# A change to a kernel

A Trainium2 kernel in raw Bass. Each change is traced through the code before it is run; then its result is given, and at the end why.

## The inputs

From the reference program:

~~~python
D_MODEL = 2048
BATCH = 1
SEQ = 256
DEPTH = 2
CHUNK = 64
N_MIXERS = 2
Q_BLOCK = 128
MLA_HEADS = 16
QK_NOPE = 128
QK_ROPE = 64
V_HEAD = 128
Q_LORA = 512
KV_LORA = 512
ROPE_THETA = 10000.0
MLA_QK = QK_NOPE + QK_ROPE
MLA_WIDTH = MLA_HEADS * V_HEAD
MLA_IN = Q_LORA + KV_LORA + QK_ROPE + MLA_WIDTH
ML_HEADS = 8
ML_QK = 128
ML_V = 256
ML_QK_WIDTH = ML_HEADS * ML_QK
ML_WIDTH = ML_HEADS * ML_V
CONV_W = 4
ML_IN = 2 * ML_QK_WIDTH + 2 * ML_WIDTH + 2 * ML_HEADS + ML_WIDTH
ALPHA = (2 * DEPTH) ** 0.25
BETA = (8 * DEPTH) ** -0.25
EPS = 1e-6
DEPTH_2 = 1
HEAD_DIM = 128
N_HEADS_A = D_MODEL // 256
N_KV_A = max(1, N_HEADS_A // 4)
N_HEADS_B = D_MODEL // 256
GRID_W = 64
NA_ROWS = 8
NA_COLS = 16
ROPE_AXIS_DIM = HEAD_DIM // 2
D_FF = -(-(8 * D_MODEL) // (3 * 256)) * 256
NORM_EPS = 1e-6
D_IN = sum(IN_SPLITS)
_drawn_inputs = setup_inputs
def setup_inputs(seed=0):
    out = dict(first_inputs(seed))
    for name, value in second_inputs(seed + 1).items():
        if name != "x":
            out[name + "_2"] = value
    return out
def setup_inputs(seed=0):
    import zlib
    import numpy as np
    out = dict(_drawn_inputs(seed))
    spreads = {}
    factors = {'mla_q_norm': 8.0,
     'mla_kv_norm': 8.0,
     'ml_conv_b': 8.0,
     'ml_head_norm': 8.0,
     'b_ada_2': 3.21,
     'norm1_w_2': 8.0,
     'q_norm_w_2': 8.0,
     'k_norm_w_2': 8.0,
     'nat_rpb_2': 8.0,
     'norm2_w_2': 3.644}
    for name, (base, spread) in spreads.items():
        noise = np.random.default_rng([zlib.crc32(name.encode()), seed]).standard_normal(out[name].shape)
        drawn = base * np.exp(spread * noise) if base else spread * noise
        out[name] = __import__('jax').numpy.asarray(drawn.astype(out[name].dtype))
    for name, factor in factors.items():
        out[name] = (out[name] * factor).astype(out[name].dtype)
    return out
~~~

## The kernel

This version passes the check below. Parts that the changes do not touch are left out, as marked.

~~~python
from contextlib import ExitStack
import concourse.bass as bass
from concourse import mybir
import numpy as np
ALU = mybir.AluOpType
ACT = mybir.ActivationFunctionType
AX_X = mybir.AxisListType.X
F32 = mybir.dt.float32
F32R = mybir.dt.float32r
I32 = mybir.dt.int32
P = 128
SEQ = 256
TOK = SEQ // P
D = 2048
KD = D // P
COLS = 1024
HALF = 512
RING = 4
# ... lines 19 to 23 left out
ML_H, ML_QK, ML_V = 8, 128, 256
ML_SCALE = float(ML_QK) ** -0.5
TAPS = 4
N_A, N_KV, HD = 8, 2, 128
GRID_W, NA_COLS, REL_R, REL_C = 64, 16, 6, 31
# ... lines 29 to 33 left out
for _name, _n in (("q_norm", 4), ("kv_norm", 4), ("ln_w0", 16), ("ln_b0", 16), ("head_norm", 16), ("conv_w", 64),
                  ("conv_b", 16), ("norm1", 16), ("norm2", 16), ("c", 16)):
# ... lines 36 to 38 left out
for _name, _n in (("ident", 128), ("inv_freq", 32), ("causal", 256), ("window", 64), ("toeplitz", 191),
                  ("cos", 128), ("sin", 128), ("select", 1024)):
# ... lines 41 to 49 left out
B_CONV = B_MO + 32
B_VOZ = B_CONV + 32
B_LO = B_VOZ + 96
# ... lines 53 to 55 left out
B_KB = B_QB + 16
B_VB = B_KB + 16
B_MERGE = B_VB + 16
B_WO = B_MERGE + 96
B_FFN = B_WO + 32
B_DOWN = B_FFN + 16 * FFN_PASSES
# ... lines 62 to 69 stand in the diff
GROUP = {}
LAST_IN_GROUP = {}
FREED = {}
SPLIT_BASE = {}
_total = {"act": 0, "dve": 0, "split": 0, "taps": 0, "product": 0}
_group, _last = 1, {0: None, 1: None}
for _entry in TURN_PLAN:
    _name, _who = _entry.split(":")
    _name, _, _at = _name.partition("@")
# ... lines 79 to 82 left out
    SPLIT_BASE[_name] = _total[_kind]
    _total[_kind] += int(_who[len(_kind):] or 1)
    FREED[_name] = (_kind, _total[_kind])
LAST_BLOCK = {"c": B_Z, "z0": B_Z + 16, "z1": B_QN, "qn0": B_QN + 4, "qn1": B_QR, "qr": B_KN, "kn0": B_KN + 4,
              "kn1": B_V, "v0": B_V + 4, "v1": B_MO, "mo0": B_MO + 16, "mo1": B_CONV, "mlq": B_CONV + 16,
              "mlk": B_VOZ, "lo0": B_LO + 16, "lo1": B_QA, "qa": B_KVA, "kva": B_QB, "qb": B_KB, "kb": B_VB,
              "vb": B_MERGE, "wo0": B_WO + 16, "wo1": B_FFN, "down0": B_DOWN + KF, "down1": B_DOWN + 2 * KF}
for _n, _name in enumerate(("mv0", "mv1", "mo_0", "mo_1", "mz0", "mz1")):
    LAST_BLOCK[_name] = B_VOZ + 16 * (_n + 1)
for _name, _end in (("ga0", 16), ("ga1", 32), ("gb0", 48), ("gb1", 64), ("oa0", 72), ("ob0", 80), ("oa1", 88),
                    ("ob1", 96)):
# ... lines 94 to 107 stand in the diff
for _name, _n in ADA_BESIDE.items():
    ADA_FIRST[_name] = sum(ADA_BESIDE[_m] for _m in ADA_FIRST)
N_UNITS = sum(ADA_BESIDE.values()) // KD
def two_block_kernel(nc, positions, x, xT, pack, const, gate_b, qk_norm, rpbT, mla_w_in, mla_w_qb, mla_w_kvb,
                     mla_w_out, ml_w_in, ml_w_out, ln_w, ln_b, w_ada, b_ada, w_in, w_oa, w_ob, w_out, w_gate, w_up,
                     w_down, final_w, out):
    K = 1024
    BASE = 16512
    with ExitStack() as ctx:
        def at(name, kb, shape, dt=F32):
            return nc.alloc_sbuf_tensor_at(name, shape, dt, offset=BASE + int(kb * K))
        def sem(name):
            return ctx.enter_context(nc.semaphore(name))
        raw = at("raw", 0, [P, RING, COLS])
        hi = at("hi", 16, [P, RING, COLS], F32R)
        lo = at("lo", 32, [P, RING, COLS], F32R)
        XH = at("XH", 48, [P, KD, SEQ], F32R)
        XL = at("XL", 64, [P, KD, SEQ], F32R)
# ... lines 126 to 152 left out
        qkT = at("qkT", 144, [P, ML_H, 2, SEQ])
        h_tok = at("h_tok", 144, [P, ML_H, TOK, ML_V])
        mv = at("mv", 160, [P, TOK, ML_H, ML_V + 1])
        conv_tmp = at("conv_tmp", 177, [P, 8, SEQ])
        oz = at("oz", 176.5, [P, TOK, D])
        z_tmp = at("z_tmp", 136, [P, TOK, COLS])
        decay = at("decay", 192.5, [P, 2, 384])
        select = at("select", 195.5, [8, ML_H, P])
# ... lines 161 to 186 left out
        ident = at("ident", 204, [P, P])
# ... lines 188 to 192 left out
        st = at("st", 206.25, [P, TOK, 4, 6])
        mvar = at("mvar", 206.4375, [P, TOK, 2])
        ss = at("ss", 206.46875, [P, 32])
        ra = at("ra", 206.59375, [P, 32])
        ry = at("ry", 206.71875, [P, 32])
# ... lines 198 to 215 left out
        gi = at("gi", 129, [8, SEQ])
        gf = at("gf", 130, [8, SEQ])
        ge = at("ge", 131, [8, SEQ])
        gF = at("gF", 132, [8, SEQ])
        gM = at("gM", 133, [8, SEQ])
        causal = at("causal", 134, [P, SEQ])
        G_col = at("G_col", 135, [P, TOK, ML_H])
        E_col = at("E_col", 135.0625, [P, TOK, ML_H])
        dens = at("dens", 135.125, [P, 16])
        dinv = at("dinv", 135.1875, [P, 16])
# ... lines 226 to 234 left out
        ps = ctx.enter_context(nc.psum_tensor("ps", [P, 8 * HALF], F32))
        w_landed = [sem(f"w_landed{i}") for i in range(RING)]
        hi_ready, lo_ready = sem("hi_ready"), sem("lo_ready")
        block_done = sem("block_done")
        tiles_turned = sem("tiles_turned")
        turn_done = sem("turn_done")
        tile_split = sem("tile_split")
        taps_done = sem("taps_done")
        product_done = sem("product_done")
        freed_sem = {"act": sem("act_freed"), "dve": sem("dve_freed"), "split": tile_split, "taps": taps_done,
                     "product": product_done}
        ada_landed = [sem(f"ada_landed{i}") for i in range(RING)]
        ada_used = sem("ada_used")
        acc_zero = sem("acc_zero")
        bias_landed = [sem(f"bias_landed{i}") for i in range(4)]
        s_dve, s_act = sem("s_dve"), sem("s_act")
        events = {}
        def ev(name):
            if name not in events:
                events[name] = sem("e_" + name)
            return events[name]
        def att_sems(tag):
# ... lines 257 to 264 stand in the diff
        def complete(name):
            if name in BANKS_BEFORE:
                return tiles_turned, BANKS_BEFORE[name] + 4
            return (block_done, LAST_BLOCK[name]) if name in LAST_BLOCK else (turn_done, TURN_COUNT[name])
        def grp(name):
            return GROUP[name] * 4 * HALF
        def T(name, tok, w=COLS):
# ... lines 272 to 282 left out
        flat = "p a b -> p (a b)"
        block = ctx.enter_context(nc.Block())
        @block.sync
        def _(sp):
            def rows(w, k):
                return w[bass.ds(k * P, P), :] if not isinstance(k, int) else w[k * P:(k + 1) * P, :]
            def stream(n0, nb, source):
                first = 0
                if n0 == 0:
                    for j in range(RING):
                        dst, src = source(j, j)
                        sp.dma_start(dst, src).then_inc(w_landed[j], 16)
                    first = 1
                with sp.Fori(first, nb // RING) as g:
                    for j in range(RING):
                        dst, src = source(RING * g + j, j)
                        sp.wait_ge(lo_ready, n0 + RING * g + j - RING + 1)
                        sp.dma_start(dst, src).then_inc(w_landed[j], 16)
            def plain(w, c0):
                return lambda k, j: (raw[:, j, :], rows(w, k)[:, c0:c0 + COLS])
            def head_cols(w, per, h0, nh, off, width):
                def source(k, j):
                    src = rows(w, k).rearrange("p (h e) -> p h e", e=per)[:, h0:h0 + nh, off:off + width]
# ... lines 306 to 332 left out
            def two_rows(k, j):
                src = pairs[k] if isinstance(k, int) else pairs[bass.ds(k, 1), :, :, :].rearrange("b p a n -> (b p) a n")
# ... lines 335 to 362 left out
        def _(pool):
# ... lines 364 to 370 left out
            def ada_units(u0, u1):
# ... lines 372 to 378 left out
                if u0 == 0:
# ... lines 380 to 382 left out
                    u0 = 1
# ... lines 384 to 386 left out
            def init_acc(i, acc, b0, n, zeroed):
                nc.gpsimd.memset(acc, 0.0).then_inc(acc_zero, 1)
                pool.wait_ge(acc_zero, zeroed)
                pool.dma_start(acc[0:1, :], b_ada[0:1, b0:b0 + n]).then_inc(bias_landed[i], 16)
# ... lines 391 to 406 left out
            for half in range(2):
                load("small2", small_raw[:, :, 32 * half:32 * half + 8],
                     ml_w_in[0][:, 6144 + 8 * half:6152 + 8 * half].rearrange("(k p) n -> p k n", p=P))
            init_acc(1, acc_g[:, :], 2 * D, D, 2)
            ada_units(5, 7)
            pool.wait_ge(*complete("gates"))
            for half in range(2):
                load("gate_bias", gate_bias[32 * half:32 * half + 8, :], gate_b[8 * half:8 * half + 8, :])
# ... lines 415 to 421 stand in the diff
            load("tables2", sin2[:, :, :].rearrange(flat), cst("sin"))
            load("tables2", qkn[:, 0, :], qk_norm[0:1, :].partition_broadcast(P))
            load("tables2", qkn[:, 1, :], qk_norm[1:2, :].partition_broadcast(P))
            load("toep", toep[:, :], cst("toeplitz"))
            load("window", window[:, :], cst("window"))
            nc.gpsimd.memset(rel[:, :, :], 0.0).then_inc(ev("rel_zero"), 1)
# ... lines 428 to 431 left out
            pool.wait_ge(*complete("ada1"))
            init_acc(2, acc_s[:, :, :].rearrange(flat), 3 * D, 2 * D, 3)
            pool.wait_ge(*complete("g1"))
# ... lines 435 to 439 left out
        def _(act):
            own = [0]
            def link(ins):
                own[0] += 1
                ins.then_inc(s_act, 1)
                act.wait_ge(s_act, own[0])
            def hi_block(n, j, count):
# ... lines 447 to 449 left out
                nc.scalar.copy(hi[:, j, :], raw[:, j, :]).then_inc(hi_ready, 1)
            def first4(n0):
                for j in range(RING):
                    hi_block(n0 + j, j, landed(n0 + j, j))
            def rest(n0, nb):
                c0 = landed(n0, 0)
# ... lines 456 to 463 stand in the diff
                return grp(name)
            def bank_turned(name, n):
                act.wait_ge(tiles_turned, BANKS_BEFORE[name] + n + 1)
            def each_tok(name, dst, func=None, scale=1.0, width=COLS, src=lambda ap: ap):
                turn(name)
                for tok in range(TOK):
                    if func is not None:
                        ins = nc.scalar.activation(dst(tok), src(T(name, tok, width)), func)
                    elif scale != 1.0:
                        ins = nc.scalar.mul(dst(tok), src(T(name, tok, width)), scale)
                    else:
                        ins = nc.scalar.copy(dst(tok), src(T(name, tok, width)))
                ins.then_inc(freed_sem["act"], 1)
            def whole(name, dst, scale=1.0, width=4 * HALF):
                g = turn(name)
                src = ps[:, g:g + width]
                (nc.scalar.mul(dst, src, scale) if scale != 1.0 else nc.scalar.copy(dst, src)) \
                    .then_inc(freed_sem["act"], 1)
            def operand_full(names, event, gain, shift):
                for n, name in enumerate(names):
                    g = grp(name)
                    for k in range(8):
                        kk = 8 * n + k
                        if k % 2 == 0:
                            bank_turned(name, k // 2)
                        if kk >= 4 and kk % 2 == 0:
                            act.wait_ge(tile_split, SPLIT_BASE[names[0]] + kk // 2 - 1)
# ... lines 491 to 495 left out
            def half_squares(q, event, scratch):
                for tok in range(TOK):
                    act.wait_ge(ev(event), 2 * q + tok + 1)
                    nc.scalar.activation(scratch(tok, q), X[:, tok, q * COLS:(q + 1) * COLS], ACT.Square,
                                         accum_out=ss[:, 2 * q + tok:2 * q + tok + 1]).then_inc(ev("x_squares"), 1)
            def rms_tile(n, squares):
                act.wait_ge(ev("x_squares"), squares)
                act.wait_ge(ev("rms"), n)
                nc.scalar.mul(h_norm[:, 1, :], X[:, 1, :], ry[:, 1:2]).then_inc(ev("h_normed"), 1)
# ... lines 505 to 584 left out
            for q, name in enumerate(("mlq", "mlk")):
# ... lines 586 to 592 left out
                for k in range(8):
                    act.wait_ge(taps_done, 8 * q + k + 1)
                    nc.scalar.activation(qkT[:, k, q, :], conv_tmp[:, k, :], ACT.Silu).then_inc(ev("qk"), 1)
# ... lines 596 to 601 left out
            def v_out(name, q):
                each_tok(name, lambda t: mv[:, t, 4 * q:4 * q + 4, 0:ML_V],
                         src=lambda ap: ap.rearrange("p (h e) -> p h e", e=ML_V))
# ... lines 605 to 607 left out
            nc.scalar.activation(ge[:, :], ge[:, :], ACT.Ln, bias=1.0).then_inc(ev("log1p"), 1)
            rest(B_VOZ + 16, 16)
            act.wait_ge(ev("stabiliser"), 1)
            nc.scalar.activation(gF[:, :], gF[:, :], ACT.Exp, scale=-1.0).then_inc(ev("exp_m"), 1)
            first4(B_VOZ + 32)
            v_out("mv1", 1)
            rest(B_VOZ + 32, 16)
            first4(B_VOZ + 48)
            each_tok("mo_0", lambda t: oz[:, t, 0:COLS], ACT.Sigmoid)
# ... lines 617 to 635 stand in the diff
                        if u >= 4:
# ... lines 637 to 648 stand in the diff
            nc.scalar.copy(toep_r[:, :], toep[:, :]).then_inc(ev("toep_r"), 1)
            act.wait_ge(ev("rel"), 64)
            nc.scalar.copy(rel_parts[:, :, :], rel[:, :, :]).then_inc(ev("rel_hi"), 1)
            rest(B_LO + 16, 16)
            first4(B_QA)
            for name, kc0, kc1 in (("biasa", 0, 40), ("biasb", 40, GRID_W)):
                g = turn(name)
# ... lines 656 to 660 left out
                ins.then_inc(freed_sem["act"], 1)
# ... lines 662 to 667 left out
            act.wait_ge(freed_sem["dve"], FREED["ada1"][1])
# ... lines 669 to 689 left out
            for n, (name, sig) in enumerate((("ga0", sig_a), ("ga1", sig_a), ("gb0", sig_b), ("gb1", sig_b))):
                first4(B_MERGE + 16 * (n + 1))
                c0 = n % 2 * COLS
# ... lines 693 to 698 left out
            for name in ("mTa", "mTb"):
                g = grp(name)
                for k in range(4):
                    k0 = (8 if name == "mTb" else 0) + 2 * k
# ... lines 703 to 754 left out
            for tok in range(TOK):
                nc.scalar.mul(X[:, tok, 0:COLS], X[:, tok, 0:COLS], ry[:, tok:tok + 1]).then_inc(ev("result0"), 1)
        @block.vector
        def _(dve):
            own = [0]
            def mark(ins):
                own[0] += 1
                ins.then_inc(s_dve, 1)
                return own[0]
            def after(n):
                dve.wait_ge(s_dve, n)
            def link(ins):
                after(mark(ins))
# ... lines 768 to 771 left out
            def ada_block(u, k):
# ... lines 773 to 779 left out
                nc.vector.scalar_tensor_tensor(out=acc, in0=ada_raw[:, m % RING, :], scalar=c_act[:, k:k + 1], in1=acc,
                                               op0=ALU.mult, op1=ALU.add).then_inc(ada_used, 1)
            def first4(n0):
                for j in range(RING):
                    lo_block(n0 + j, j)
            def rest(n0, nb, name=None, hooks=()):
                if name not in ADA_BESIDE and not hooks:
                    with dve.Fori(1, nb // RING) as g:
                        for j in range(RING):
# ... lines 789 to 799 stand in the diff
                        hooks[done]()
            def turn(name):
                dve.wait_ge(*complete(name))
                return grp(name)
            def free(ins):
                ins.then_inc(freed_sem["dve"], 1)
            rms_done = [0]
            def rsqrt(n, scale, src, event=None):
                a, y, t = ra[:, 0:n], ry[:, 0:n], rt[:, 0:n]
                link(nc.vector.tensor_scalar(a, src, scale, EPS, ALU.mult, ALU.add))
                link(nc.vector.tensor_scalar(t.bitcast(I32), a.bitcast(I32), 1, None, ALU.logical_shift_right))
                link(nc.vector.tensor_scalar(y.bitcast(I32), t.bitcast(I32), -1.0, 1597463007.0, ALU.mult, ALU.add))
                for _i in range(3):
                    link(nc.vector.scalar_tensor_tensor(out=t, in0=y, scalar=-0.5, in1=y, op0=ALU.mult, op1=ALU.mult))
                    link(nc.vector.tensor_tensor(t, t, a, ALU.mult))
                    ins = nc.vector.scalar_tensor_tensor(out=y, in0=t, scalar=1.5, in1=y, op0=ALU.add, op1=ALU.mult)
                    if event is not None and _i == 2:
                        rms_done[0] += 1
                        ins.then_inc(event, 1)
                        dve.wait_ge(event, rms_done[0])
                    else:
                        link(ins)
# ... lines 822 to 828 left out
            def residual(name, q):
# ... lines 830 to 837 left out
                for tok in range(TOK):
                    if tok == 0:
                        after(n_first)
                    else:
                        dve.wait_ge(freed_sem["dve"], FREED[name][1])
# ... lines 843 to 850 left out
            def split_operand(first, event):
                for k in range(0, KD, 2):
                    src = tmp[:, (k % 4) * SEQ:(k % 4 + 2) * SEQ]
# ... lines 854 to 1009 left out
            for q, name in enumerate(("mlq", "mlk")):
                first4((B_CONV + 16, B_VOZ)[q])
                g = turn(name)
                n0 = own[0]
                for s in range(1, TAPS):
                    for k in range(8):
# ... lines 1016 to 1024 left out
                        ins.then_inc(taps_done, 1) if s == TAPS - 1 else mark(ins)
# ... lines 1026 to 1039 left out
            dve.wait_ge(freed_sem["dve"], FREED["gates"][1])
            link(nc.vector.tensor_scalar(ge[:, :], gf[:, :], -1.0, None, ALU.mult))
            nc.vector.tensor_tensor(ge[:, :], ge[:, :], gf[:, :], ALU.min).then_inc(ev("neg_abs"), 1)
# ... lines 1043 to 1047 left out
            link(nc.vector.tensor_tensor(gi[:, :], gi[:, :], gF[:, :], ALU.subtract))
            link(nc.vector.tensor_tensor_scan(gM[:, :], gi[:, :], gi[:, :], 0.0, ALU.max, ALU.max))
            mark(nc.vector.tensor_scalar(ge[:, :], gM[:, :], -1.0, None, ALU.mult))
            nc.vector.tensor_tensor(gF[:, :], gF[:, :], gM[:, :], ALU.add).then_inc(ev("stabiliser"), 1)
            rest(B_VOZ + 16, 16, "mv1")
            first4(B_VOZ + 32)
            rest(B_VOZ + 32, 16, "mo_0")
# ... lines 1055 to 1062 stand in the diff
                    o = oz[:, tok, q * COLS:(q + 1) * COLS]
                    ins = nc.vector.tensor_tensor(o, o, z_tmp[:, tok, :], ALU.mult)
# ... lines 1065 to 1130 stand in the diff
            first4(B_QA)
            dve.wait_ge(ev("rel_hi"), 1)
            nc.vector.tensor_tensor(rel_parts[64:, :, :], rel[64:, :, :], rel_parts[64:, :, :].bitcast(F32),
                                    ALU.subtract).then_inc(ev("rel_parts"), 1)
            residual("lo1", 1)
            mean_and_rstd()
# ... lines 1137 to 1149 left out
            def rms_rows(n_squares, src):
                dve.wait_ge(ev("x_squares"), n_squares)
                if src is None:
                    src = ss[:, 4:6]
# ... lines 1154 to 1164 left out
            def norm_heads(x, heads, which):
                sq = tmp[:, 0:heads * HD].rearrange("p (h e) -> p h e", e=HD)
# ... lines 1167 to 1308 left out
            def ffn_out(p, parity):
# ... lines 1310 to 1315 left out
                nc.vector.tensor_tensor(FL[sl], tmp[:, :].rearrange("p (k t) -> p k t", k=4), FH[sl].bitcast(F32),
                                        ALU.subtract).then_inc(ev("ffn_lo"), 1)
# ... lines 1318 to 1331 left out
            dve.wait_ge(freed_sem["act"], FREED["g2"][1])
# ... lines 1333 to 1348 left out
        def _(pe):
            mm = nc.tensor.matmul
            def start(name):
                if LAST_IN_GROUP[name] is not None:
                    kind, n = FREED[LAST_IN_GROUP[name]]
                    pe.wait_ge(freed_sem[kind], n)
# ... lines 1355 to 1361 stand in the diff
                    j = b % RING
                    pe.wait_ge(lo_ready, n0 + b + 1)
                    for sub in range(per_block):
                        k = b * per_block + sub
                        if need is not None:
                            pe.wait_ge(*need(k))
                        for tok in range(TOK):
                            xh, xl = (m[:, k, tok * P:(tok + 1) * P] for m in (H, L))
                            for x, w, first in ((xh, hi, k == 0), (xh, lo, False), (xl, hi, False)):
                                for c in range(COLS // per_block // HALF):
                                    o = g + (2 * tok + c) * HALF
                                    c0 = (sub + c) * HALF
# ... lines 1374 to 1379 stand in the diff
                        o = g + m * SEQ
                        ins = mm(ps[:, o:o + SEQ], w[:, j, m * P:(m + 1) * P], x(k),
                                 start=first and lead and m % 2 == 0, stop=last and w is lo, skip_group_check=True)
                ins.then_inc(block_done, 1)
            def feature_major(name, n0, nb, H, L, need=None, per=1):
                g = start(name)
                for j in range(RING):
                    pe.wait_ge(lo_ready, n0 + j + 1)
                    if need is not None:
                        pe.wait_ge(need[0], need[1] + j // per + 1)
                    feature_block(g, j, j, lambda k: H[:, k, :], lambda k: L[:, k, :], j == 0,
                                  nb == RING and j == RING - 1)
                if nb > RING:
                    with pe.Fori(1, nb // RING) as gg:
                        for j in range(RING):
                            pe.wait_ge(lo_ready, RING * gg + (n0 + j + 1))
                            if need is not None:
                                pe.wait_ge(need[0], RING // per * gg + (need[1] + j // per + 1))
# ... lines 1398 to 1407 left out
            def transposes(name, tiles):
                g = start(name)
                for n, (o, src) in enumerate(tiles):
                    ins = nc.tensor.transpose(ps[0:src.shape[1], g + o:g + o + P], src, ident[:, :])
                    if name in BANKS_BEFORE and n % 4 == 3:
                        ins.then_inc(tiles_turned, 1)
                if name not in BANKS_BEFORE:
                    done(ins)
            def operand_tiles(src, k0):
                return [(k * SEQ + tok * P, src[:, tok, (k0 + k) * P:(k0 + k + 1) * P])
                        for k in range(8) for tok in range(TOK)]
            def attention(S, units, pr, prT, yt, keys, operands, values):
                for i in range(units + 6):
                    if i < units:
# ... lines 1422 to 1427 left out
                        for n, (q, kk) in enumerate(ops):
                            ins = mm(ps[:, b:b + nk], q, kk, start=(n == 0), stop=(n == len(ops) - 1),
                                     skip_group_check=True)
# ... lines 1431 to 1466 left out
            pe.wait_ge(ev("ident"), 16)
            pe.wait_ge(freed_sem["act"], FREED["kr"][1])
# ... lines 1469 to 1473 left out
            transposes("cT", operand_tiles(c_tok, 0))
# ... lines 1475 to 1487 left out
            pe.wait_ge(freed_sem["act"], FREED["krT"][1])
# ... lines 1489 to 1495 left out
            token_major("mo0", B_MO, 16, XH, XL, lambda k: (A1["lo"], k + 1))
            token_major("mo1", B_MO + 16, 16, XH, XL)
            pe.wait_ge(ev("normed"), 2)
            transposes("x1Ta", operand_tiles(X, 0))
            transposes("x1Tb", operand_tiles(X, 8))
            feature_major("mlq", B_CONV, 16, XH, XL, (tile_split, SPLIT_BASE["x1Ta"]), 2)
# ... lines 1502 to 1559 stand in the diff
                pe.wait_ge(ada_used, 16 * units)
                for vec in range(2):
                    for k in range(KD):
                        o = g + 16 * vec + k
                        ins = mm(ps[:, o:o + 1], acc_s[:, vec, k * P:(k + 1) * P], ones[:, 0:1], start=True, stop=True,
                                 skip_group_check=True)
                done(ins)
# ... lines 1567 to 1575 left out
            for name, kc0, kc1 in (("biasa", 0, 40), ("biasb", 40, GRID_W)):
                g = start(name)
                for kc in range(kc0, kc1):
                    o = g + (kc - kc0) // 10 * HALF + (kc - kc0) % 10 * N_A * REL_R
                    c0 = GRID_W - 1 - kc
# ... lines 1581 to 1586 left out
            transposes("hTa", operand_tiles(h_norm, 0))
            transposes("hTb", operand_tiles(h_norm, 8))
            token_major("qa", B_QA, 16, XH, XL, lambda k: (tile_split, SPLIT_BASE["hTa"] + k // 2 + 1))
# ... lines 1590 to 1596 left out
            pe.wait_ge(freed_sem["act"], FREED["kaT"][1])
# ... lines 1598 to 1613 left out
            transposes("mTa", operand_tiles(merged, 0))
            m_tiles = lambda k: (tile_split, SPLIT_BASE["mTa"] + k // 2 + 1)
            token_major("wo0", B_WO, 16, XH, XL, m_tiles, blocks=(0, 5))
            pe.wait_ge(ev("merged"), 4)
            transposes("mTb", operand_tiles(merged, 8))
# ... lines 1619 to 1622 left out
            transposes("h2Ta", operand_tiles(h_norm, 0))
# ... lines 1624 to 1666 left out
    for half in range(2):
# ... lines 1668 to 1671 left out
    tok = np.arange(SEQ)
# ... lines 1673 to 1713 left out
~~~

## The check

Each version is built for the chip and then run in the instruction-level simulator with its race detector on. The run must end, and the outputs must be finite and agree with the reference within bounds. A version can fail by a data race, a semaphore race, a deadlock, NaN or inf, wrong values, a read of memory that it has not written, or a refusal by the build. The simulator fills memory that was never written with NaN and refuses most reads of bytes that still belong to an earlier tile.

## Change 1, to the kernel above

~~~diff
--- before.py
+++ after.py
@@ -62,8 +62,8 @@
 N_BLOCKS = B_DOWN + 2 * KF
 TURN_PLAN = (
     "c:dve z0:act kr:act krt@0:act z1@1:act cT:split8 qn0:act qn1:act qr:act kn0:dve kn1:dve v0:act v1:act qrT:act krT:act "
-    "mo0:dve mo1:dve x1Ta:split4 x1Tb:split4 mlq:taps8 mlk:taps8 mv0:act gates:dve mv1:act mo_0:act mo_1:act "
-    "mz0:act mz1:act lo0@0:dve lo1:dve biasa:act biasb:act ada1:dve g1:act hTa:split4 hTb:split4 qa:act kva:act qb:act kb:act vb:act "
+    "mo0:dve mo1:dve x1Ta@1:split4 x1Tb:split4 mlq:taps8 mlk:taps8 mv0:act gates:dve mv1:act mo_0:act mo_1:act "
+    "mz0:act mz1@0:act yTa:split8 lo0:dve yTb:split8 lo1@1:dve biasa:act biasb:act ada1:dve g1:act hTa:split4 hTb:split4 qa:act kva:act qb:act kb:act vb:act "
     "qaT:act kaT:act ga0:act ga1:act gb0:act gb1:act oa0:dve ob0:dve oa1:dve ob1:dve "
     "mTa:split4 wo0:dve mTb:split4 wo1@1:dve ada2:dve h2Ta:split4 h2Tb:split4").split() \
     + [f"ffn{i}:product1" for i in range(FFN_PASSES)] + ["g2:act", "down0:dve", "down1:dve"]
@@ -94,14 +94,14 @@
     LAST_BLOCK[_name] = B_MERGE + _end
 for _p in range(FFN_PASSES):
     LAST_BLOCK[f"ffn{_p}"] = B_FFN + 16 * (_p + 1)
-BANKS_BEFORE = {_name: 4 * _n for _n, _name in enumerate(("cT", "x1Ta", "x1Tb", "hTa", "hTb", "mTa", "mTb", "h2Ta",
+BANKS_BEFORE = {_name: 4 * _n for _n, _name in enumerate(("cT", "x1Ta", "x1Tb", "yTa", "yTb", "hTa", "hTb", "mTa", "mTb", "h2Ta",
                                                           "h2Tb"))}
 TURN_COUNT = {}
 for _name in GROUP:
     if _name not in LAST_BLOCK and _name not in BANKS_BEFORE:
         TURN_COUNT[_name] = len(TURN_COUNT) + 1
 ADA_BESIDE = {"z0": 16, "z1": 16, "mo0": 16, "mo1": 16, "mlq": 12, "mlk": 12, "mv0": 20, "mv1": 16, "mo_0": 20,
-              "mo_1": 20, "mz0": 14, "mz1": 14,
+              "mo_1": 20, "mz0": 6, "mz1": 6, "lo0": 16,
               "qa": 16, "kb": 8, "vb": 16, "ga0": 22, "ga1": 22, "gb0": 22, "gb1": 22, "oa0": 6, "ob0": 6, "oa1": 6,
               "ob1": 6, "wo0": 20, "wo1": 20}
 ADA_FIRST = {}
@@ -257,8 +257,8 @@
             return {n: sem(f"{tag}_{n}") for n in ("scored", "maxed", "exped", "turned", "copied", "summed", "scaled",
                                                    "backed", "hi", "lo")}
         A1, A3 = att_sems("mla"), att_sems("blk")
-        M2 = {n: sem(f"ml_{n}") for n in ("prep", "prepc", "st", "bc", "arg", "exp", "w", "pv", "h", "sq", "y", "yT",
-                                          "hi", "lo")}
+        M2 = {n: sem(f"ml_{n}") for n in ("prep", "prepc", "st", "bc", "arg", "exp", "w", "pv", "h", "sq", "y",
+                                          "hi")}
         def col(name, k):
             o = PACK[name][0] + k
             return pk[:, o:o + 1]
@@ -415,7 +415,7 @@
             load("causal", causal[:, :], cst("causal"))
             load("select", select[:, :, :].rearrange(flat), cst("select", 0, 8))
             ada_units(7, 12)
-            pool.wait_ge(M2["lo"], 16)
+            pool.wait_ge(tile_split, SPLIT_BASE["yTb"] + 8)
             load("rows1", *bcast(row_w[:, :], ln_w[1:2, :]))
             load("rows1", *bcast(row_b[:, :], ln_b[1:2, :]))
             load("tables2", cos2[:, :, :].rearrange(flat), cst("cos"))
@@ -456,8 +456,9 @@
                 with act.Fori(1, nb // RING) as g:
                     for j in range(RING):
                         hi_block(RING * g + (n0 + j), j, 16 * g + c0)
-            def rest_blocks(n0, b0, b1):
+            def rest_blocks(n0, b0, b1, before=lambda b: None):
                 for b in range(b0, b1):
+                    before(b)
                     hi_block(n0 + b, b % RING, landed(n0 + b, b % RING))
             def turn(name):
                 act.wait_ge(*complete(name))
@@ -617,19 +618,13 @@
             rest(B_VOZ + 48, 16)
             first4(B_VOZ + 64)
             each_tok("mo_1", lambda t: oz[:, t, COLS:], ACT.Sigmoid)
-            rest(B_VOZ + 64, 16)
-            first4(B_VOZ + 80)
-            each_tok("mz0", lambda t: z_tmp[:, t, :], ACT.Silu)
-            rest(B_VOZ + 80, 16)
-            first4(B_LO)
-            act.wait_ge(ev("z_used"), 1)
-            each_tok("mz1", lambda t: z_tmp[:, t, :], ACT.Silu)
-            for i in range(ML_H + 2):
-                if i < ML_H:
-                    act.wait_ge(M2["arg"], i + 1)
-                    nc.scalar.activation(decay[:, i % 2, :], decay[:, i % 2, :], ACT.Exp).then_inc(M2["exp"], 1)
-                if i >= 2:
-                    h = i - 2
+            def heads_before(b):
+                if b >= 6 and (b - 6) % 4 == 0:
+                    h = (b - 6) // 4
+                    act.wait_ge(M2["arg"], h + 1)
+                    nc.scalar.activation(decay[:, h % 2, :], decay[:, h % 2, :], ACT.Exp).then_inc(M2["exp"], 1)
+                if b >= 9 and (b - 9) % 4 == 0:
+                    h = (b - 9) // 4
                     for tok in range(TOK):
                         u = 2 * h + tok
                         act.wait_ge(M2["h"], u + 1)
@@ -637,12 +632,20 @@
                             act.wait_ge(M2["sq"], u - 3)
                         nc.scalar.activation(tmp[:, (u % 4) * ML_V:(u % 4 + 1) * ML_V], h_tok[:, h, tok, :], ACT.Square,
                                              accum_out=ss[:, u:u + 1]).then_inc(M2["sq"], 1)
-            for h in range(ML_H):
-                act.wait_ge(M2["yT"], h + 1)
-                for half in range(2):
-                    k = 2 * h + half
-                    nc.scalar.mul(XH[:, k, :], ps[:, h * HALF + half * SEQ:h * HALF + (half + 1) * SEQ],
-                                  col("head_norm", k)).then_inc(M2["hi"], 1)
+            rest_blocks(B_VOZ + 64, 4, 20, heads_before)
+            each_tok("mz0", lambda t: z_tmp[:, t, :], ACT.Silu)
+            rest_blocks(B_VOZ + 64, 20, 36, heads_before)
+            act.wait_ge(ev("z_used"), 1)
+            each_tok("mz1", lambda t: z_tmp[:, t, :], ACT.Silu)
+            for name, k0, b0, b1 in (("yTa", 0, 4, 8), ("yTb", 8, 8, 16)):
+                for k in range(8):
+                    if k % 2 == 0:
+                        bank_turned(name, k // 2)
+                    o = grp(name) + k * SEQ
+                    nc.scalar.mul(XH[:, k0 + k, :], ps[:, o:o + SEQ], col("head_norm", k0 + k)).then_inc(M2["hi"], 1)
+                    if k0 == 0 and k == 3:
+                        heads_before(37)
+                rest_blocks(B_LO, b0, b1)
             rest(B_LO, 16)
             first4(B_LO + 16)
             act.wait_ge(ev("toep"), 16)
@@ -789,11 +792,14 @@
                             lo_block(RING * g + (n0 + j), j)
                     return
                 rest_blocks(n0, RING, nb, nb, name, hooks)
-            def rest_blocks(n0, b0, b1, nb, name=None, hooks=()):
+            def rest_blocks(n0, b0, b1, nb, name=None, hooks=(), before=lambda b: None, beside=None):
+                name, start = beside or (name, 0)
+                nb -= start
                 count = ADA_BESIDE.get(name, 0)
                 for b in range(b0, b1):
+                    before(b)
                     lo_block(n0 + b, b % RING)
-                    done = b - RING
+                    done = b - start - RING
                     for m in range(count * done // (nb - RING), count * (done + 1) // (nb - RING)):
                         ada_block((ADA_FIRST[name] + m) // KD, (ADA_FIRST[name] + m) % KD)
                     if done < len(hooks):
@@ -1055,8 +1061,6 @@
             first4(B_VOZ + 48)
             rest(B_VOZ + 48, 16, "mo_1")
             first4(B_VOZ + 64)
-            rest(B_VOZ + 64, 16, "mz0")
-            first4(B_VOZ + 80)
             def gate_z(name, q):
                 dve.wait_ge(freed_sem["act"], FREED[name][1])
                 for tok in range(TOK):
@@ -1065,66 +1069,89 @@
                     if tok == 0:
                         mark(ins)
                 ins.then_inc(ev("z_used"), 1)
-            gate_z("mz0", 0)
-            rest(B_VOZ + 80, 16, "mz1")
-            first4(B_LO)
+            def decay_argument(h):
+                b = 4 * HALF
+                if h == 0:
+                    dve.wait_ge(M2["prep"], 1)
+                    mark(nc.vector.tensor_copy(G_col[:, :, :].rearrange(flat), ps[:, 6 * HALF:6 * HALF + 16]))
+                    nc.vector.tensor_copy(E_col[:, :, :].rearrange(flat), ps[:, 6 * HALF + 16:6 * HALF + 32]) \
+                      .then_inc(M2["prepc"], 1)
+                    dve.wait_ge(M2["prepc"], 1)
+                    after(own[0])
+                    dve.wait_ge(ev("causal"), 16)
+                dve.wait_ge(M2["bc"], h + 1)
+                if h >= 2:
+                    dve.wait_ge(M2["pv"], 2 * (h - 1))
+                mark(nc.vector.scalar_tensor_tensor(out=decay[:, h % 2, 0:SEQ], in0=ps[:, b:b + SEQ],
+                                                    scalar=G_col[:, 0, h:h + 1], in1=causal[:, :], op0=ALU.add,
+                                                    op1=ALU.add))
+                nc.vector.scalar_tensor_tensor(out=decay[:, h % 2, SEQ:SEQ + P], in0=ps[:, b + P:b + SEQ],
+                                               scalar=G_col[:, 1, h:h + 1], in1=causal[:, 0:P], op0=ALU.add,
+                                               op1=ALU.add).then_inc(M2["arg"], 1)
+            def weights(h):
+                dve.wait_ge(M2["exp"], h + 1)
+                dve.wait_ge(M2["st"], h + 1)
+                nc.vector.scalar_tensor_tensor(out=decay[:, h % 2, :], in0=ps[:, 5 * HALF:5 * HALF + 384],
+                                               scalar=ML_SCALE, in1=decay[:, h % 2, :], op0=ALU.mult, op1=ALU.mult) \
+                  .then_inc(M2["w"], 1)
+            def head_result(h):
+                for tok in range(TOK):
+                    u = 2 * h + tok
+                    b = (6 + tok) * HALF
+                    dve.wait_ge(M2["pv"], u + 1)
+                    d = dens[:, u:u + 1]
+                    link(nc.vector.tensor_scalar(d, ps[:, b + ML_V:b + ML_V + 1], -1.0, None, ALU.mult))
+                    link(nc.vector.tensor_tensor(d, d, ps[:, b + ML_V:b + ML_V + 1], ALU.max))
+                    link(nc.vector.tensor_tensor(d, d, E_col[:, tok, h:h + 1], ALU.max))
+                    link(nc.vector.reciprocal(dinv[:, u:u + 1], d))
+                    nc.vector.tensor_scalar(h_tok[:, h, tok, :], ps[:, b:b + ML_V], dinv[:, u:u + 1], None,
+                                            ALU.mult).then_inc(M2["h"], 1)
+            def norm_factors(u0):
+                if u0:
+                    dve.wait_ge(M2["y"], u0)
+                dve.wait_ge(M2["sq"], u0 + 8)
+                rsqrt(8, 1.0 / ML_V, ss[:, u0:u0 + 8])
+            def gated(u0, n):
+                dve.wait_ge(ev("z_used"), 1 + u0 // 8)
+                for u in range(u0, u0 + n):
+                    h, tok = u // 2, u % 2
+                    o = oz[:, tok, h * ML_V:(h + 1) * ML_V]
+                    nc.vector.scalar_tensor_tensor(out=o, in0=h_tok[:, h, tok, :], scalar=ry[:, u % 8:u % 8 + 1], in1=o,
+                                                   op0=ALU.mult, op1=ALU.mult).then_inc(M2["y"], 1)
+            def heads_before(b):
+                if b >= 5 and (b - 5) % 4 == 0:
+                    decay_argument((b - 5) // 4)
+                if b >= 6 and (b - 6) % 4 == 0:
+                    weights((b - 6) // 4)
+                if b >= 8 and b % 4 == 0:
+                    head_result(b // 4 - 2)
+                if b == 23:
+                    gate_z("mz0", 0)
+                if b == 26:
+                    norm_factors(0)
+                if b in (27, 31):
+                    gated(b - 27, 4)
+            rest_blocks(B_VOZ + 64, 4, 16, 16, "mz0", before=heads_before)
+            rest_blocks(B_VOZ + 64, 16, 20, 32, before=heads_before)
+            rest_blocks(B_VOZ + 64, 20, 32, 32, before=heads_before, beside=("mz1", 16))
+            rest_blocks(B_VOZ + 64, 32, 36, 36, before=heads_before)
+            head_result(7)
+            def split_y(name, k0):
+                for k in range(8):
+                    dve.wait_ge(M2["hi"], k0 + (k | 1) + 1)
+                    o = grp(name) + k * SEQ
+                    nc.vector.scalar_tensor_tensor(out=XL[:, k0 + k, :], in0=ps[:, o:o + SEQ],
+                                                   scalar=col("head_norm", k0 + k),
+                                                   in1=XH[:, k0 + k, :].bitcast(F32), op0=ALU.mult, op1=ALU.subtract) \
+                      .then_inc(tile_split, 1)
+            split_y("yTa", 0)
+            rest_blocks(B_LO, 4, 6, 16, "lo0")
             gate_z("mz1", 1)
-            dve.wait_ge(M2["prep"], 1)
-            mark(nc.vector.tensor_copy(G_col[:, :, :].rearrange(flat), ps[:, 6 * HALF:6 * HALF + 16]))
-            nc.vector.tensor_copy(E_col[:, :, :].rearrange(flat), ps[:, 6 * HALF + 16:6 * HALF + 32]) \
-              .then_inc(M2["prepc"], 1)
-            dve.wait_ge(M2["prepc"], 1)
-            after(own[0])
-            dve.wait_ge(ev("causal"), 16)
-            for i in range(ML_H + 2):
-                if i < ML_H:
-                    h = i
-                    b = (2 + h % 2) * HALF
-                    dve.wait_ge(M2["bc"], h + 1)
-                    if h >= 2:
-                        dve.wait_ge(M2["pv"], 2 * (h - 1))
-                    mark(nc.vector.scalar_tensor_tensor(out=decay[:, h % 2, 0:SEQ], in0=ps[:, b:b + SEQ],
-                                                        scalar=G_col[:, 0, h:h + 1], in1=causal[:, :], op0=ALU.add,
-                                                        op1=ALU.add))
-                    nc.vector.scalar_tensor_tensor(out=decay[:, h % 2, SEQ:SEQ + P], in0=ps[:, b + P:b + SEQ],
-                                                   scalar=G_col[:, 1, h:h + 1], in1=causal[:, 0:P], op0=ALU.add,
-                                                   op1=ALU.add).then_inc(M2["arg"], 1)
-                if 1 <= i <= ML_H:
-                    h = i - 1
-                    b = (h % 2) * HALF
-                    dve.wait_ge(M2["exp"], h + 1)
-                    dve.wait_ge(M2["st"], h + 1)
-                    nc.vector.scalar_tensor_tensor(out=decay[:, h % 2, :], in0=ps[:, b:b + 384], scalar=ML_SCALE,
-                                                   in1=decay[:, h % 2, :], op0=ALU.mult, op1=ALU.mult) \
-                      .then_inc(M2["w"], 1)
-                if i >= 2:
-                    h = i - 2
-                    for tok in range(TOK):
-                        u = 2 * h + tok
-                        b = (4 + u % 4) * HALF
-                        dve.wait_ge(M2["pv"], u + 1)
-                        d = dens[:, u:u + 1]
-                        link(nc.vector.tensor_scalar(d, ps[:, b + ML_V:b + ML_V + 1], -1.0, None, ALU.mult))
-                        link(nc.vector.tensor_tensor(d, d, ps[:, b + ML_V:b + ML_V + 1], ALU.max))
-                        link(nc.vector.tensor_tensor(d, d, E_col[:, tok, h:h + 1], ALU.max))
-                        link(nc.vector.reciprocal(dinv[:, u:u + 1], d))
-                        nc.vector.tensor_scalar(h_tok[:, h, tok, :], ps[:, b:b + ML_V], dinv[:, u:u + 1], None,
-                                                ALU.mult).then_inc(M2["h"], 1)
-            dve.wait_ge(M2["sq"], 16)
-            dve.wait_ge(ev("z_used"), 2)
-            rsqrt(16, 1.0 / ML_V, ss[:, 0:16])
-            for u in range(16):
-                h, tok = u // 2, u % 2
-                o = oz[:, tok, h * ML_V:(h + 1) * ML_V]
-                nc.vector.scalar_tensor_tensor(out=o, in0=h_tok[:, h, tok, :], scalar=ry[:, u:u + 1], in1=o,
-                                               op0=ALU.mult, op1=ALU.mult).then_inc(M2["y"], 1)
-            for k in range(KD):
-                b = (k // 2) * HALF + (k % 2) * SEQ
-                dve.wait_ge(M2["hi"], (k | 1) + 1)
-                nc.vector.scalar_tensor_tensor(out=XL[:, k, :], in0=ps[:, b:b + SEQ], scalar=col("head_norm", k),
-                                               in1=XH[:, k, :].bitcast(F32), op0=ALU.mult, op1=ALU.subtract) \
-                  .then_inc(M2["lo"], 1)
-            rest(B_LO, 16)
+            norm_factors(8)
+            gated(8, 8)
+            rest_blocks(B_LO, 6, 8, 16, "lo0")
+            split_y("yTb", 8)
+            rest_blocks(B_LO, 8, 16, 16, "lo0")
             first4(B_LO + 16)
             residual("lo0", 0)
             rest(B_LO + 16, 16)
@@ -1355,7 +1382,8 @@
                 return grp(name)
             def done(ins):
                 ins.then_inc(turn_done, 1)
-            def token_major(name, n0, nb, H, L, need=None, width=COLS, per_block=1, blocks=None):
+            def token_major(name, n0, nb, H, L, need=None, width=COLS, per_block=1, blocks=None,
+                            then=lambda b: None):
                 b0, b1 = blocks or (0, nb)
                 g = start(name) if b0 == 0 else grp(name)
                 for b in range(b0, b1):
@@ -1374,6 +1402,7 @@
                                     ins = mm(ps[:, o:o + HALF], x, w[:, j, c0:c0 + HALF], start=first,
                                              stop=(k == nb * per_block - 1 and x is xl), skip_group_check=True)
                     ins.then_inc(block_done, 1)
+                    then(b)
             def feature_block(g, k, j, H, L, first, last):
                 for m in range(8):
                     for w, x, lead in ((hi, H, True), (hi, L, False), (lo, H, False)):
@@ -1502,58 +1531,63 @@
             feature_major("mlk", B_CONV + 16, 16, XH, XL)
             token_major("mv0", B_VOZ, 16, XH, XL)
             small_linear("gates", 40, 2)
-            for n, name in enumerate(("mv1", "mo_0", "mo_1", "mz0", "mz1")):
+            for n, name in enumerate(("mv1", "mo_0", "mo_1")):
                 token_major(name, B_VOZ + 16 * (n + 1), 16, XH, XL)
-            pe.wait_ge(freed_sem["act"], FREED["mz1"][1])
-            pe.wait_ge(ev("exp_m"), 1)
-            for n, src in enumerate((gi, gF)):
+            def prepare_heads():
+                pe.wait_ge(freed_sem["act"], FREED["mo_1"][1])
+                pe.wait_ge(ev("exp_m"), 1)
+                for n, src in enumerate((gi, gF)):
+                    for tok in range(TOK):
+                        o = 6 * HALF + 16 * n + 8 * tok
+                        ins = nc.tensor.transpose(ps[:, o:o + 8], src[:, tok * P:(tok + 1) * P], ident[0:8, 0:8])
+                ins.then_inc(M2["prep"], 1)
+                pe.wait_ge(ev("select"), 16)
+                pe.wait_ge(ev("qk"), 16)
+            def head_scores(h):
+                if h >= 1:
+                    pe.wait_ge(M2["arg"], h)
+                b = 4 * HALF
+                mm(ps[:, b:b + SEQ], select[:, h, :], ge[:, :], start=True, stop=True,
+                   skip_group_check=True).then_inc(M2["bc"], 1)
+                if h >= 1:
+                    pe.wait_ge(M2["w"], h)
+                b = 5 * HALF
+                kk, qq = qkT[:, h, 1, :], qkT[:, h, 0, :]
+                mm(ps[:, b:b + SEQ], kk[:, 0:P], qq, start=True, stop=True, skip_group_check=True)
+                mm(ps[:, b + SEQ:b + SEQ + P], kk[:, P:SEQ], qq[:, P:SEQ], start=True, stop=True,
+                   skip_group_check=True).then_inc(M2["st"], 1)
+            def head_values(h):
+                pe.wait_ge(M2["w"], h + 1)
+                d = decay[:, h % 2, :]
                 for tok in range(TOK):
-                    o = 6 * HALF + 16 * n + 8 * tok
-                    ins = nc.tensor.transpose(ps[:, o:o + 8], src[:, tok * P:(tok + 1) * P], ident[0:8, 0:8])
-            ins.then_inc(M2["prep"], 1)
-            pe.wait_ge(ev("select"), 16)
-            pe.wait_ge(ev("qk"), 16)
-            for i in range(ML_H + 1):
-                if i < ML_H:
-                    h = i
-                    if h >= 2:
-                        pe.wait_ge(M2["arg"], h - 1)
-                    b = (2 + h % 2) * HALF
-                    mm(ps[:, b:b + SEQ], select[:, h, :], ge[:, :], start=True, stop=True,
-                       skip_group_check=True).then_inc(M2["bc"], 1)
-                    if h >= 2:
-                        pe.wait_ge(M2["w"], h - 1)
-                    b = (h % 2) * HALF
-                    kk, qq = qkT[:, h, 1, :], qkT[:, h, 0, :]
-                    mm(ps[:, b:b + SEQ], kk[:, 0:P], qq, start=True, stop=True, skip_group_check=True)
-                    mm(ps[:, b + SEQ:b + SEQ + P], kk[:, P:SEQ], qq[:, P:SEQ], start=True, stop=True,
-                       skip_group_check=True).then_inc(M2["st"], 1)
-                if i >= 1:
-                    h = i - 1
-                    pe.wait_ge(M2["w"], h + 1)
-                    d = decay[:, h % 2, :]
-                    for tok in range(TOK):
-                        u = 2 * h + tok
-                        if u >= 4:
-                            pe.wait_ge(M2["h"], u - 3)
-                        elif u >= 2:
-                            pe.wait_ge(M2["prepc"], 1)
-                        b = (4 + u % 4) * HALF
-                        parts = [(d[:, 0:P], 0)] if tok == 0 else [(d[:, P:SEQ], 0), (d[:, SEQ:SEQ + P], 1)]
-                        for n, (w, s) in enumerate(parts):
-                            ins = mm(ps[:, b:b + ML_V + 1], w, mv[:, s, h, :], start=(n == 0),
-                                     stop=(n == len(parts) - 1), skip_group_check=True)
-                        ins.then_inc(M2["pv"], 1)
-            for h in range(ML_H):
-                pe.wait_ge(M2["y"], 2 * h + 2)
-                for half in range(2):
-                    for tok in range(TOK):
-                        o = h * HALF + half * SEQ + tok * P
-                        c0 = h * ML_V + half * P
-                        ins = nc.tensor.transpose(ps[:, o:o + P], oz[:, tok, c0:c0 + P], ident[:, :])
-                ins.then_inc(M2["yT"], 1)
-            pe.wait_ge(M2["lo"], 8)
-            token_major("lo0", B_LO, 16, XH, XL, lambda k: (M2["lo"], k + 1))
+                    if h >= 1:
+                        pe.wait_ge(M2["h"], 2 * (h - 1) + tok + 1)
+                    else:
+                        pe.wait_ge(M2["prepc"], 1)
+                    b = (6 + tok) * HALF
+                    parts = [(d[:, 0:P], 0)] if tok == 0 else [(d[:, P:SEQ], 0), (d[:, SEQ:SEQ + P], 1)]
+                    for n, (w, s) in enumerate(parts):
+                        ins = mm(ps[:, b:b + ML_V + 1], w, mv[:, s, h, :], start=(n == 0),
+                                 stop=(n == len(parts) - 1), skip_group_check=True)
+                    ins.then_inc(M2["pv"], 1)
+            def heads_after(b):
+                if b == 0:
+                    prepare_heads()
+                if b % 4 == 0:
+                    head_scores(b // 4)
+                if b % 4 == 3:
+                    head_values(b // 4)
+            token_major("mz0", B_VOZ + 64, 16, XH, XL, then=heads_after)
+            token_major("mz1", B_VOZ + 80, 16, XH, XL, then=lambda b: heads_after(16 + b))
+            pe.wait_ge(M2["w"], ML_H)
+            pe.wait_ge(M2["y"], 8)
+            pe.wait_ge(M2["h"], 16)
+            transposes("yTa", operand_tiles(oz, 0))
+            y_tiles = lambda k: (tile_split, SPLIT_BASE["yTa"] + k + 1)
+            token_major("lo0", B_LO, 16, XH, XL, y_tiles, blocks=(0, 6))
+            pe.wait_ge(M2["y"], 16)
+            transposes("yTb", operand_tiles(oz, 8))
+            token_major("lo0", B_LO, 16, XH, XL, y_tiles, blocks=(6, 16))
             token_major("lo1", B_LO + 16, 16, XH, XL)
             def ada_columns(name, units):
                 g = start(name)
~~~

### Trace

1. Hunks in order.
 - TURN_PLAN: `x1Ta@1`, `mz1@0`, new `yTa:split8`, `yTb:split8`, `lo1@1`. This shifts the PSUM groups.
 - BANKS_BEFORE gains yTa and yTb. ADA_BESIDE becomes mz0 6, mz1 6, lo0 16.
 - M2 loses "yT" and "lo". The pool gate becomes `tile_split`.
 - Scalar `rest_blocks` gains `before`. The Scalar mLSTM section is rewritten with hooks per weight block, over hi, XH, tmp, decay, ss.
 - Vector `rest_blocks` gains `before` and `beside`. The Vector section becomes hooks over decay, dens, h_tok, oz, XL in banks 4 to 7.
 - Tensor `token_major` gains `then`. Heads run inside mz0 and mz1, and y is transposed in two halves around lo0.

2. Groups. Do the heads' banks 4 to 7 clash with mz0/mz1? The line that assigns a group is left out. If a name without `@` takes the other group, then x1Ta is 1, x1Tb 0, mlq 1, mlk 0, mv0 1, gates 0, mv1 1, mo_0 0, mo_1 1, mz0 0, mz1 0, yTa 1, lo0 0, yTb 1, lo1 1. mz0 and mz1 then hold banks 0 to 3. `prepare_heads` waits `FREED["mo_1"]`, so banks 4 to 7 are empty before the first head.

3. Ada counts. Before, mz0 and mz1 gave 14+14=28; now 6+6+16=28. For mz1, `beside=("mz1", 16)` makes nb 16 and done 0..11 over b=20..31, which is all 6. For lo0, done runs 0..11 over b=4..15, which is all 16. The total reaches 192 = 12 units, matching `ada_units(7, 12)`, which the pool issues before its new wait on yTb. Closed.

4. Head banks. Bank 4 is written by `head_scores(h)` after `M2["arg"] >= h`. Bank 5 follows `M2["w"] >= h`. Bank 6+tok follows `M2["h"] >= 2*(h-1)+tok+1`, or `prepc` for h=0, which covers the G/E columns in bank 6. decay[h%2] is rewritten after `pv >= 2*(h-1)`, that is, after head h-2. h_tok overlays qkT per head, and head h's scores finish before its values do. The single-buffered banks hold.

5. Deadlock, with b counted from B_VOZ+64.
 - Head 0: Tensor hook 0 gives bc and st; Vector b=5 gives arg 1; Scalar b=6 gives exp 1; Vector b=6 gives w 1; Tensor hook 3 gives pv 2; Vector b=8 gives h 2; Scalar b=9 gives sq 2.
 - Head 3: scores at hook 12, arg at 17, w at 18, values at hook 15, result at b=20, squares at 21. `norm_factors(0)` at b=26 needs sq 8, which is met.
 - Head 7: scores at hook 28, arg at b=33, w at b=34; hook 31 waits for w 8. If block 33 needs its ring slot freed by block 29, that block is already done. `head_result(7)` follows block 35, and `heads_before(37)` squares it.
 No cycle appears.

6. y halves. yTa waits w 8, y 8, h 16, so the banks are drained and oz heads 0 to 3 are gated. Scalar writes XH after `bank_turned`, which follows all mz1 matmuls on the same in-order queue. `split_y` waits `M2["hi"] >= k0+(k|1)+1`, so Scalar has finished a bank before Vector reads it. `norm_factors(8)` waits y 8 before overwriting ry. yTb waits y 16 and, through `start`, yTa's eight splits. These orders close.

7. Weight blocks of lo0 on Vector. Blocks 0..3 are b=32..35 of `rest_blocks(B_VOZ + 64, 32, 36, 36, ...)`, since B_LO = B_VOZ + 96. Then come 4..6, 6..8 and 8..16. The old `rest(B_LO, 16)` is removed there. Each block is made once.

8. The same on Scalar. `rest_blocks(B_VOZ + 64, 20, 36, heads_before)` covers lo0 blocks 0..3. The loop over `("yTa", 0, 4, 8), ("yTb", 8, 8, 16)` ends each trip with `rest_blocks(B_LO, b0, b1)`, so it makes 4..7 and then 8..15. After the loop stand `rest(B_LO, 16)` and `first4(B_LO + 16)`, both unchanged context lines. Is that `rest` empty? Its body is `act.Fori(1, nb // RING)` with nb=16, so g=1,2,3 and j=0..3: blocks 4..15 again. Twelve blocks are copied a second time.

9. Do waits hold the second copy back? The copy line is `nc.scalar.copy(hi[:, j, :], raw[:, j, :]).then_inc(hi_ready, 1)`; the preceding lines of `hi_block` are left out. Their arguments are block numbers B_LO+4 and up and landed counts, all identical to the first pass. Semaphores that only rise satisfied those waits already, so they add no order. The first repeated copy writes hi[:, 0, :] right after the copy for block 15.

10. Who uses slot 0 then? It holds block 12's operand. Tensor reads hi[:, 0, :] for block 12, and Vector forms lo from raw and hi of block 12. On the natural rule that a slot is reused after the block four earlier, the first copy for block 15 waited for block 11 only, so nothing orders the repeated write after the block 12 reads. The source is also exposed: sync issues block 16's DMA into raw[:, 0, :] once `lo_ready` counts block 12, and no wait relates the repeated read to that DMA. The overview page of the Trainium skill says that engines run in parallel and synchronise only through semaphores, so neither pair has an order.

11. Consequence for counts. hi_ready gains 12 extra increments, so for later blocks Vector's hi wait can pass before the matching hi exists, which widens the overlap in lo1. These increments all come from one engine and raise no wait above its reachable value, so the first symptom is the unordered memory access rather than a hang.

12. Weighing. The head pipeline, the groups, the ada counts and the y halves trace cleanly. The repeated `rest(B_LO, 16)` on Scalar is certain on every schedule: it overwrites hi slots against Tensor and Vector reads, and reads raw against incoming DMAs. Wrong values would follow, but the race detector should meet the unordered accesses first. The forecast is a data race at the end of lo0's weight blocks.

Verdict before the run: it fails with a data race (chance of passing: 4 in 100).

### Result

The version failed with a data race.

~~~text
RaceCondition: Single-core race (core 0)
READ(raw_49) without proper synchronization with prior op WRITE(raw_49) that updates w_landed0 to 1024, but this READ only waited on w_landed0 >= 1008. The prior op is SDMA packets on HWDGE queue of SP (qSPDynamicHW) engines 0,1,2,3,4,5,6,7,8,9,10,11,12,13,14,15 (#254 on engine 0).
Prior Instruction I-1142 :  SP DMACopy out=[dt.float32@raw_49_set:[[4096, 128], [1, 1024]], R64[SP_bcreg0_lo:SP_bcreg0_hi]] in=[dt.float32@in_ml_w_out_dram_set:R[SP_tmp_1140][[2048, 128], [1, 1024]], R64[SP_bcreg0_lo:SP_bcreg0_hi]] queue=qSPDynamicHW mode=Copy oob_is_err=True cce_op=AluOpType.bypass single_packet=False ant_dge_precooked=True  update:S[w_landed0]+=16
Current Instruction I-4017 : ACT TensorCopy wait:S[block_done]>=R[Activation_tmp_4014] out=[dt.float32r@hi_50_set:[[4096, 128], [1, 1024]]] in=[dt.float32@raw_49_set:[[4096, 128], [1, 1024]]]  update:S[hi_ready]++1
~~~

## Trying a fix

Steps 8 to 10 found this: ACT I-4017, the repeated copy, reads raw_49 against SP I-1142, an ml_w_out DMA raising w_landed0 to 1024; the read waited only for 1008. Scalar's retained `rest(B_LO, 16)` must go, because its loop already makes all twelve blocks.

~~~diff
--- before.py
+++ after.py
@@ -647,5 +647,4 @@
                         heads_before(37)
                 rest_blocks(B_LO, b0, b1)
-            rest(B_LO, 16)
             first4(B_LO + 16)
             act.wait_ge(ev("toep"), 16)
~~~

Scalar then makes lo0 blocks 0 to 3 in the mz1 call, 4 to 7 and 8 to 15 in the loop, and lo1 follows at `B_LO + 16`. hi_ready again gains one increment per block, as on Vector. The deletion adds no wait or storage. The remaining risk is a second fault in the head pipeline, which ran before the reported copy without an error, or in the later group order. Chance of passing: 88 in 100.

The patched version passed the check.

The run confirms that, with the repeated pass gone, the Scalar split, the head pipeline and the order of the y halves pass the check together; none was tested alone, and the patched version was not run on a chip. The deletion cures the fault, adds no wait and gives up no part of the change. The printed Vector calls make each lo0 block once, so no second place needs mending.

## Why change 1 failed

The deciding rule is that engines run in parallel and are ordered only through semaphores, as the Trainium skill's architecture overview states. A DMA issued by another engine, as SP's is here, likewise needs a semaphore wait to order it against an engine's access to the same bytes. In the kernel before the change the same line was the only pass over blocks 4 to 15, after `first4(B_LO)`, so its waits were not yet satisfied by an earlier pass.

A chip would be exposed too (not run): a copy can meet a half-landed block. If Vector's `lo_block`, whose lines are left out, waits for a count of `hi_ready`, the surplus can also let Vector subtract a stale `hi`.

The trace in hindsight. Steps 8 to 10 decided it, and they hold. Recounted: 64 + 24 + 76 + 28 = 192 ada blocks, 12 units; head 7's argument falls at b=33 and its weights at b=34. Step 2 rested on the left-out group assignment, and step 10's slot rule on left-out lines of `hi_block`; the message's `block_done` wait on the copy fits the latter. The step 10 overwrite of `hi` was not reported, and comes from the same line, which the patched version lacks. That version's pass supports the head pipeline in the simulator only.

To carry over. When a bulk loop over ring blocks is broken into pieces on several engines, count on each engine that every block is produced exactly once, and check the unchanged lines just after the edited loop for a leftover pass whose waits are already satisfied.
